# A change to a kernel

A Trainium2 kernel in raw Bass. Each change is traced through the code before it is run; then its result is given, and at the end why.

## The inputs

From the reference program:

~~~python
D_MODEL = 1024
BATCH = 1
SEQ = 256
DEPTH = 2
N_HEADS = 16
HEAD_DIM = 64
ATTN_DIM = N_HEADS * HEAD_DIM
ROT_DIM = HEAD_DIM // 4
ROPE_THETA = 500000.0
D_FF = 2816
FFN_RESIDUAL_WEIGHT = 0.5
N_A_LAYERS = DEPTH // 2
N_B_LAYERS = DEPTH - N_A_LAYERS
DILATION_PAIRS = ((128, 1), (512, 4), (2048, 16))
MOBA_BLOCK = 256
MOBA_TOPK = 3
MOBA_Q_CHUNK = 32
RMS_EPS = 1e-6
N_HEADS_2 = D_MODEL // HEAD_DIM
N_A = max(1, DEPTH // 2)
N_B = DEPTH - N_A
DECAY_LORA = 64
AAA_LORA = 64
MV_LORA = 32
GATE_LORA = 160
N_GROUPS = 4
EXP_PER_GROUP = 8
N_EXPERTS = N_GROUPS * EXP_PER_GROUP
TOP_K = 2
D_EXPERT = 512
EXPERT_BLOCK = 128
Q_BLOCK = 128
DEEPNORM_ALPHA = (2 * DEPTH) ** 0.25
DEEPNORM_BETA = (8 * DEPTH) ** -0.25
LN_EPS = 1e-5
GN_EPS = 64e-5
QK_EPS = 1e-6
_drawn_inputs = setup_inputs
def setup_inputs(seed=0):
    out = dict(first_inputs(seed))
    for name, value in second_inputs(seed + 1).items():
        if name != "x":
            out[name + "_2"] = value
    return out
def setup_inputs(seed=0):
    import zlib
    import numpy as np
    out = dict(_drawn_inputs(seed))
    spreads = {}
    factors = {'ffn1_norm': 2.936,
     'mix_norm': 4.013,
     'ffn2_norm': 3.53,
     'kv_norm': 5.969,
     'ada_b_2': 3.335,
     'rw_w1_2': 8.0,
     'rw_w2_2': 8.0,
     'rw_a0_2': 3.789,
     'rw_a1_2': 4.847,
     'rw_a2_2': 4.551,
     'rw_kk_2': 7.821,
     'rw_ka_2': 4.831,
     'rw_gn_g_2': 7.006,
     'rw_gn_b_2': 5.946,
     'kv_ada_w_2': 4.991,
     'kv_ada_b_2': 8.0,
     'kv_knorm_2': 8.0,
     'fx_qnorm_2': 8.0,
     'moe_bgrp_2': 5.873,
     'moe_bexp_2': 8.0}
    for name, (base, spread) in spreads.items():
        noise = np.random.default_rng([zlib.crc32(name.encode()), seed]).standard_normal(out[name].shape)
        drawn = base * np.exp(spread * noise) if base else spread * noise
        out[name] = __import__('jax').numpy.asarray(drawn.astype(out[name].dtype))
    for name, factor in factors.items():
        out[name] = (out[name] * factor).astype(out[name].dtype)
    return out
~~~

## The kernel

This version passes the check below. Parts that the changes do not touch are left out, as marked.

~~~python
from contextlib import ExitStack, contextmanager
import numpy as np
import concourse.bass as bass
from concourse import mybir
F32 = mybir.dt.float32
F32R = mybir.dt.float32r
I32 = mybir.dt.int32
U32 = mybir.dt.uint32
ALU = mybir.AluOpType
ACT = mybir.ActivationFunctionType
AX = mybir.AxisListType
P = 128
SEQ, D = 256, 1024
TB = SEQ // P
KC = D // P
# ... lines 16 to 20 left out
R = 6
UNIT = 2048
BANK = 512
NEG = -1.0e30
RMS_EPS = 1e-6
LN_EPS = 1e-5
# ... lines 27 to 111 left out
SPLIT = [("ffn0", 3 * NSLAB), ("qkv_a", 12), ("wo_a", 4), ("ffn1", 3 * NSLAB), ("kv_b", 8), ("ffn2", 3 * NSLAB),
         ("q_b", 4), ("wo_b", 4), ("ffn3", 3 * NSLAB), ("kv_f", 8), ("qg_f", 8), ("wo_f", 4)]
SPLIT_AT = {n: sum(k for _, k in SPLIT[:i]) for i, (n, _) in enumerate(SPLIT)}
SPLIT_NO = {n: i for i, (n, _) in enumerate(SPLIT)}
# ... lines 116 to 123 left out
PROJ_AT, PROJ_TAKES, PROJ_DONE, _b = {}, [], [], 0
_taken, _sums = {"act": 0, "dve": 0}, 0
for _name, _k, _eng in PROJ:
    PROJ_AT[_name] = _b
    _b += _k
    for _ in range(_k):
# ... lines 130 to 133 left out
TRANS = ["ffn0", "mix_a", "q_a", "k_a", "o_a", "ffn1", "kv", "k_b", "ffn2", "mix_b", "q_b", "o_b", "ffn3",
         "mix_r", "y_r", "moe0", "kv_f", "mix_f", "k_f", "q_f", "o_f", "moe1"]
ROWS = ["final_norm", "sh_m0", "sc_m0", "w0", "a0", "k_k", "k_a", "r_k", "gn_g", "gn_b", "gt_m0", "ln_g0", "ln_b0",
        "sh_f0", "sc_f0", "gt_f0", "ln_g1", "ln_b1", "sh_kv", "sc_kv", "sh_m1", "sc_m1", "gt_m1", "ln_g2", "ln_b2",
        "sh_f1", "sc_f1", "gt_f1", "ln_g3", "ln_b3"]
NROW = 6
# ... lines 140 to 146 stand in the diff
                                            "sh_m1", "sc_m1", "gt_m1", "sh_f1", "sc_f1", "gt_f1"])}
def build(nc, A, out):
    ctx = ExitStack()
    with ctx:
# ... lines 151 to 157 left out
        def sem(name):
            return ctx.enter_context(nc.semaphore(name))
        ring = sb("ring", [P, R, UNIT])
        X = sb("X", [P, TB, D])
# ... lines 162 to 164 left out
        B = [sb(f"B{i}", [P, TB, D]) for i in range(10)]
        small = sb("small", [P, 512])
        def cst(name, *shape):
            a, n = CONST_AT[name]
            v = const[:, a:a + n]
            if len(shape) == 2:
                v = v.rearrange("p (a b) -> p a b", a=shape[0])
            return v
# ... lines 173 to 175 left out
        ident = cst("ident")
        bank = [ctx.enter_context(nc.psum_tensor(f"bank{i}", [P, BANK], F32)) for i in range(8)]
        Xn = B[0]
# ... lines 179 to 210 left out
        Z = sb("Z", [P, KC, HD])
        pct = sb("pct", [P, KC, 4])
        lo = sb("lo", [P, 1024])
        def tiny(i, n):
            return small_s[:, i:i + n]
# ... lines 216 to 222 stand in the diff
        rows = sb("rows", [P, NROW, D])
        bc = [rows[:, i, :] for i in range(NROW)]
        Br = {i: twin(f"B{i}", [P, UNIT]) for i in range(10)}
        ring_r, xt_r = twin("ring", [P, R, UNIT]), twin("xt", [P, KC, SEQ])
# ... lines 227 to 237 left out
        def x_lo(k):
            t, k0 = (lo_r, 0) if k < 4 else (Br[7][:, 2 * SEQ:4 * SEQ], 4) if k < 6 else (wkx_r[:, 3 * D:3 * D + 2 * SEQ], 6)
            return t[:, (k - k0) * SEQ:(k - k0 + 1) * SEQ]
        ff_h_t = [Br[7][:, D + SEQ * i:D + SEQ * (i + 1)] for i in range(4)]
        ff_lo_t = [Br[8][:, SEQ * i:SEQ * (i + 1)] for i in range(4)]
        mod_acc = [B[9][:].rearrange("p a b -> p (a b)"), rows[:, 4:6, :].rearrange("p a b -> p (a b)")]
# ... lines 244 to 247 left out
        mods = nc.dram_tensor("mod_rows", (len(MODS), MODW), F32, kind="Internal").ap()
# ... lines 249 to 287 left out
        w_free = sem("w_free")
# ... lines 289 to 291 left out
        nm_inv = sem("nm_inv")
        nm_act = sem("nm_act")
# ... lines 294 to 301 left out
        mod_pe = sem("mod_pe")
        mod_take = sem("mod_take")
# ... lines 304 to 311 stand in the diff
        tr_dve = sem("tr_dve")
        pj_pe = sem("pj_pe")
# ... lines 314 to 317 left out
        xs_lo = sem("xs_lo")
# ... lines 319 to 398 left out
        def rk_wait(eng, who, g, name):
            s, names = {"pe": (rk_pe, RK_PE), "dve": (rk_dve, RK_DVE), "act": (rk_act, RK_ACT)}[who]
            eng.wait_ge(s[g % 2], (g // 2) * len(names) + names.index(name) + 1)
        def rk_heads(g):
            return [(2 * par + pp, par, pp, 2 * (g % 4) + pp, 2 * (2 * (g % 4) + pp) + par)
                    for par in range(2) for pp in range(2)]
        def natural(v, k):
# ... lines 406 to 411 stand in the diff
            return buf[:, :, 4 * HD * q:4 * HD * (q + 1)].rearrange("p t (h d) -> p t h d", d=HD)
        def four_wide(v):
            return v.unsqueeze(3).to_broadcast([P, TB, 4, HD])
        def quarter(q):
            return q // 2, slice(BANK * (q % 2), BANK * (q % 2 + 1)), H * (q // 2) + 8 * (q % 2)
# ... lines 417 to 426 left out
            def link(self, ins):
                self.n += 1
                ins.then_inc(self.s, 1)
                self.eng.wait_ge(self.s, self.n)
# ... lines 431 to 433 left out
        def wait_taken(eng, b):
            who, n = PROJ_TAKES[b]
            eng.wait_ge(pj_act if who == "act" else pj_dve, n)
        @block.sync
        def _(sp):
            cur = Cursor()
            for h in range(TB):
                sp.dma_start(X[:, h, :], A["x"].rearrange("(h p) d -> h p d", p=P)[h]).then_inc(x_landed[h], 16)
# ... lines 442 to 444 left out
            def load(*parts):
                slot, _, pos = cur.take(len(parts))
                sp.wait_ge(w_free, pos)
                for c0, src in parts:
                    n = int(np.prod(src.shape[1:]))
                    dst = ring[0:src.shape[0], slot, c0:c0 + n]
                    if len(src.shape) == 3:
                        dst = dst.rearrange("p (a b) -> p a b", a=src.shape[1])
                    sp.dma_start(dst, src).then_inc(w_landed[slot], 16)
# ... lines 454 to 456 left out
            def ffn(g, u, d):
# ... lines 458 to 469 left out
            def finish():
                sp.wait_ge(x_final, 1)
                sp.dma_start(out.rearrange("(h p) d -> p h d", p=P), X[:]).then_inc(done, 16)
# ... lines 473 to 514 left out
        def _(pe):
            cur = Cursor()
            owed = [0]
            pe.sem_inc(w_free, R)
            def unit():
                slot, landed, _ = cur.take()
                pe.wait_ge(w_landed[slot], landed)
                return slot
            def mm(out, lhsT, rhs, start=True, stop=True, signal=None, transpose=False, tile=None):
                if transpose:
                    ins = pe.transpose(out, lhsT, rhs)
                else:
                    ins = pe.matmul(out, lhsT, rhs, start=start, stop=stop, skip_group_check=True)
                if signal is not None:
                    ins.then_inc(signal, 1)
                elif owed[0]:
                    ins.then_inc(w_free, owed[0])
                    owed[0] = 0
            def mod_sums(r):
                pe.wait_ge(mod_done, r + 1)
                if r:
# ... lines 536 to 544 stand in the diff
                if name in MODS:
# ... lines 546 to 561 stand in the diff
                pe.wait_ge(tr_dve, 2 * TRANS_AT[name] + 2)
            def project(name, lhs, halves=TB):
                first = PROJ_AT[name]
                for b in range(first, first + PROJ_N[name]):
                    if b >= 2:
                        wait_taken(pe, b - 2)
                    for u in range(2):
                        s = unit()
                        w = ring[:, s, :].rearrange("p (k n) -> p k n", k=4)
                        for h in range(halves):
                            for k in range(4):
                                kk = 4 * u + k
                                mm(bank[2 * (b % 2) + h][:, :], lhs(kk, h), w[:, k, :], kk == 0, kk == KC - 1,
                                   signal=None if k < 3 or (u == 0 and h < halves - 1) else pj_pe if u else w_free)
                    owed[0] += 1
            def project_split(name, hi_units=hi_proj):
                first = PROJ_AT[name]
                for b in range(first, first + PROJ_N[name]):
                    if b >= 2:
# ... lines 581 to 590 stand in the diff
                                kk, o = 4 * u + k, bank[2 * (b % 2) + h][:, :]
                                mm(o, xt_r[:, kk, t], hi[:, k, :], kk == 0, False)
                                mm(o, xt_r[:, kk, t], w[:, k, :], False, False)
                                mm(o, x_lo(kk)[:, t], hi[:, k, :], False, kk == KC - 1,
                                   signal=None if k < 3 or (u == 0 and h == 0) else pj_pe if u else w_free)
# ... lines 596 to 598 left out
            def split(n, x, i):
                x += SPLIT_AT[f"ffn{n}"] + 1
                pe.wait_ge(sp_lo, x if i is None else i * 6 + x)
            def three(out, whi, wlo, xhi, xlo, start, stop, signal=None):
# ... lines 603 to 608 stand in the diff
                                  for v in (ring_r[:, sg, :], ring_r[:, su, :], hi_gate(s), hi_up(s))]
                split(n, gate_unit(s), i)
                for c in range(2):
                    q = 2 * (NSLAB * n + s) + c
                    if q >= 4:
                        pe.wait_ge(ff_h, q - 3 if i is None else i * 4 + (q - 3))
# ... lines 615 to 623 stand in the diff
                            t = slice(c * P, (c + 1) * P)
                            three(bank[4 + q % 4][:, o:o + SEQ], hi[:, k, t], w[:, k, t], xt_r[:, k, :], x_lo(k),
                                  k == 0, k == KC - 1, sig)
                owed[0] += 1
            def down(n, s, i=None):
                u = unit()
                w, hi = [v.rearrange("p (c n) -> p c n", c=2) for v in (ring_r[:, u, :], hi_down(s))]
                q0, last = 2 * (NSLAB * n + s), s == NSLAB - 1
                split(n, down_unit(s), i)
                def add(h, e, c, stop, signal):
                    q, t, d = (q0 + c) % 4, slice(h * P, (h + 1) * P), slice(e * BANK, (e + 1) * BANK)
                    o, first = bank[2 * h + e][:, :], s == 0 and c == 0
# ... lines 636 to 646 left out
                for c in range(2):
                    pe.wait_ge(ff_h, q0 + c + 1 if i is None else i * 4 + (q0 + c + 1))
                    for h in range(TB):
                        for e in range(2):
                            add(h, e, c, False, w_free if c and h and e else None)
# ... lines 652 to 658 stand in the diff
                    down(n, s)
                with cur.loop(pe, (NSLAB - 3) // 2, 6) as i:
# ... lines 661 to 664 left out
            def attention(n, Q_, K_, V_, bias=False):
                g = H // 2 * n
                for i in range(H // 2 + 2):
                    if i < H // 2:
# ... lines 669 to 671 left out
                        for t in range(TB):
                            for par in range(2):
# ... lines 674 to 676 left out
                                mm(o, Q_[q, r, t * P:(t + 1) * P], K_[q, r, 0:n_s], True, not bias,
                                   signal=at_s if t and not bias else None)
                                if bias:
# ... lines 680 to 682 left out
                                    mm(o, aug_l(par)[a, t * P:(t + 1) * P], aug_r[a, 0:n_s], False, True,
                                       signal=at_s if t else None)
# ... lines 685 to 699 left out
                    if 1 <= i <= H // 2:
# ... lines 701 to 704 left out
                        for par in range(2):
                            pe.wait_ge(at_e, 2 * (g + r) + par + 1)
                            for j in range(3):
                                c = slice(j * P, (j + 1) * P)
                                mm(bank[4 + par][:, c], PR[2 * (r % 2) + par][:, c], ident, transpose=True,
                                   signal=at_t if j == 2 else None)
            def gather(c, o):
                for k in range(2 * c, 2 * c + 2):
                    for t in range(TB):
# ... lines 714 to 716 left out
                        mm(a, Xlo[:, t, w], m_hot[:, t, :], False, t == TB - 1,
                           signal=mo_x if k % 2 and t else None)
# ... lines 719 to 736 left out
            def pair(n, j, i, first, last):
# ... lines 738 to 765 left out
                if not last:
                    if j == 0:
                        pe.wait_ge(mo_sel, n // 2 + 2 if i is None else i * 2 + (n // 2 + 2))
# ... lines 769 to 824 left out
            def moe(l):
                transposes(f"moe{l}")
                transposed(f"moe{l}")
                wait_taken(pe, PROJ_AT[("wo_r", "wo_f")[l]] + 1)
# ... lines 829 to 1006 left out
            def s_z(c):
                def step(g):
                    need(g, f"u_{c}")
                    t = slice(CH * c, CH * c + CH)
                    for i, par, pp, r, h in rk_heads(g):
# ... lines 1012 to 1014 left out
                        mm(o, rK[t, g // 4, hc], rV[t, g // 4, hc], False, True,
                           signal=rk_pe[g % 2] if i == 3 else None)
# ... lines 1017 to 1033 left out
            wait_taken(pe, PROJ_AT["qkv_a"] + 5)
# ... lines 1035 to 1061 left out
            wait_taken(pe, PROJ_AT["lora_a"] + 1)
            for h in range(TB):
                for j in range(2):
                    mm(bank[2 * h + j][:, :], cst("decay_upto"), rS[:, h, j * BANK:(j + 1) * BANK],
                       signal=rk_c if h and j else None)
            for h in range(TB):
                for k in range(KC):
                    mm(bank[4][:, 4 * k + 2 * h:4 * k + 2 * h + 2], rS[:, h, k * P:(k + 1) * P], cst("decay_of"),
                       signal=rk_c if h and k == KC - 1 else None)
            pe.wait_ge(lo_act, 4)
            for n, (j, h) in enumerate(((0, 0), (0, 1), (1, 0), (1, 1))):
# ... lines 1073 to 1076 left out
                mm(o, lo[0:32, 3 * SEQ:4 * SEQ][:, t], ring[0:32, s4, j * BANK:(j + 1) * BANK], False, True,
                   signal=lg_pe)
# ... lines 1079 to 1098 left out
            for h in range(TB):
                for k in range(KC):
                    t = slice(h * P, (h + 1) * P)
                    mm(bank[2 * (b % 2) + h][:, 0:H], f32(xt_r[:, k, t]), fx_w[:, k, :], k == 0, False)
                    mm(bank[2 * (b % 2) + h][:, 0:H], f32(x_lo(k)[:, t]), fx_w[:, k, :], False, k == KC - 1,
                       signal=pj_pe if k == KC - 1 else None)
# ... lines 1105 to 1109 left out
            wait_taken(pe, PROJ_AT["qg_f"] + 3)
# ... lines 1111 to 1121 left out
        def _(act):
            def transposes(name, dst, gain_name=None, scale=1.0):
                n = TRANS_AT[name]
                for b in range(2):
# ... lines 1126 to 1151 stand in the diff
                    for h in range(TB):
                        act.wait_ge(pj_pe, PROJ_DONE[first + j] + h + 1)
                        act.activation(dst(j, h), bank[2 * ((first + j) % 2) + h][:, :], ACT.Copy).then_inc(pj_act, 1)
# ... lines 1155 to 1160 left out
            def split(hi, back=None):
                slot, landed, pos = cur.take()
                act.wait_ge(w_landed[slot], landed)
                if back:
                    act.wait_ge(w_free, pos - back + R)
                act.activation(hi, ring[:, slot, :], ACT.Copy).then_inc(sp_hi, 1)
            def silu(n, i):
                act.wait_ge(ff_gu, n + 1 if i is None else i * 4 + (n + 1))
                if n >= 2:
                    act.wait_ge(ff_h, n - 1 if i is None else i * 4 + (n - 1))
# ... lines 1171 to 1194 left out
            def ffn(n):
                act.wait_ge(tr_pe, 4 * TRANS_AT[f"ffn{n}"] + 4)
                slab(n, 0)
                with cur.loop(act, (NSLAB - 3) // 2, 6) as i:
                    slab(n, 1, i)
                    slab(n, 2, i)
                slab(n, NSLAB - 2)
                slab(n, NSLAB - 1)
                split(hi_down(NSLAB - 1))
            def attention(n):
                g = H // 2 * n
                for i in range(H // 2 + 1):
                    if i < H // 2:
                        for par in range(2):
                            h = 2 * i + par
                            act.wait_ge(at_m, 2 * g + h + 1)
                            for t in range(TB):
                                v = PR[h % 4][:, score_cols(t)]
                                ins = act.activation(v, v, ACT.Exp, bias=at_neg[h % 4][:, t:t + 1], scale=-1.0,
                                                     accum_out=at_sum[:, t, h:h + 1])
                            ins.then_inc(at_e, 1)
                    if i >= 1:
                        r = i - 1
                        act.wait_ge(at_t, 2 * (g + r) + 1)
                        if g + r >= 1:
                            act.wait_ge(at_pv, g + r)
                        act.activation(PT[0], bank[4][:, 0:NP], ACT.Copy).then_inc(at_even, 1)
            def split_out(first, hi_units=hi_proj):
                if first:
                    split(hi_units(0), 2)
                else:
                    for x in range(1, 4):
                        split(hi_units(x % 2), 2 if x > 1 else None)
            def moe(l):
# ... lines 1229 to 1239 left out
                def packed(xe, c, o, v):
                    act.wait_ge(mo_x, v)
                    act.activation(xe[:, 2 * c:2 * c + 2, :], pair_of(o), ACT.Copy).then_inc(mo_xa, 1)
                def turned(m, o, v):
# ... lines 1244 to 1246 left out
                    act.activation(m_slot[(m // 2) % 2][:, x:x + 1], o[:, SEQ:SEQ + 1], ACT.Copy).then_inc(mo_gte, 1)
                def pair(n, j, i, last):
# ... lines 1249 to 1255 left out
                    act.activation(m_hT, bank[6][:, :], ACT.Copy).then_inc(mo_hte, 1)
# ... lines 1257 to 1259 left out
                    for d in range(2):
                        act.activation(ye_hi[:, d * BANK:(d + 1) * BANK], bank[2 + d][:, :], ACT.Copy).then_inc(mo_ye, 1)
# ... lines 1262 to 1265 left out
                act.activation(Xhi, Xn[:], ACT.Copy).then_inc(mo_hi, 1)
# ... lines 1267 to 1271 left out
                quad(n)
                with act.Fori(0, PAIRS // 4 - 1) as i:
                    quad(n + 2, i)
                    quad(n + 4, i)
                quad(n + PAIRS - 2, last=True)
                with overflowed(act, l):
                    act.wait_ge(ov_step[l], 1)
                    with act.Fori(0, N_EXP) as i:
                        for t in range(TB):
                            act.wait_ge(ov_gu[l], i * 2 + (t + 1))
                            act.activation(ov_h[t], bank[2 * t][:, :], ACT.Silu).then_inc(ov_silu[l], 1)
                        for t in range(TB):
                            act.wait_ge(ov_t[l], i * 2 + (t + 1))
# ... lines 1285 to 1297 stand in the diff
            transposes("q_a", QT, scale=-HD ** -0.5)
            transposes("k_a", KT)
            split_out(True)
            attention(0)
# ... lines 1302 to 1325 stand in the diff
            split_out(True)
            attention(1)
# ... lines 1328 to 1339 stand in the diff
            take("rwkv_v", columns(rV))
            for n, (o, i, f) in enumerate(((lo[0:64, 0:SEQ], bank[4][0:64, 0:SEQ], ACT.Tanh),
                                           (lo[0:64, SEQ:2 * SEQ], bank[5][0:64, 0:SEQ], ACT.Copy),
# ... lines 1343 to 1351 left out
            act.activation(hs_root, hs_sum, ACT.Sqrt).then_inc(rk_f, 1)
            act.wait_ge(rk_c, 2)
            act.activation(pct[:].rearrange("p k c -> p (k c)"), bank[4][:, 0:32], ACT.Exp).then_inc(rk_f, 1)
            for h in range(TB):
                for n, sc in enumerate((1.0, -1.0)):
                    for j in range(2):
                        act.activation(rE[n][:, h, j * BANK:(j + 1) * BANK], bank[2 * h + j][:, :], ACT.Exp,
                                       scale=sc).then_inc(rk_f, 1)
# ... lines 1360 to 1384 left out
            for duo in range(4):
                if duo % 2 == 0:
                    for b in range(4):
                        act.wait_ge(wt_pe, 8 * (duo // 2) + b + 1)
                        act.activation(AR[:, 2 * b:2 * b + 2, :, :].rearrange("p r x t -> p (r x t)"), bank[b][:, :],
                                       ACT.Copy).then_inc(wt_act, 1)
# ... lines 1391 to 1393 left out
                        step(g)
            act.wait_ge(gn_var, 1)
# ... lines 1396 to 1404 stand in the diff
            take_split("kv_f", columns(fK, fV))
            transposes("mix_f", xt_r)
# ... lines 1407 to 1409 left out
            act.activation(fx_z[1], fx_z[1], ACT.Exp, scale=-1.0).then_inc(fx_act, 1)
# ... lines 1411 to 1413 left out
            act.activation(hs_root, hs_sum, ACT.Sqrt).then_inc(rk_f, 1)
# ... lines 1415 to 1421 left out
            act.activation(hs_root, hs_sum, ACT.Sqrt).then_inc(rk_f, 1)
# ... lines 1423 to 1426 left out
            act.wait_ge(pj_act, PROJ_TAKES[PROJ_AT["qg_f"] + 3][1])
            act.activation(fG[:], fG[:], ACT.Sigmoid).then_inc(fx_act, 1)
            transposes("k_f", KT)
            transposes("q_f", QT, scale=-HD ** -0.5)
            split_out(True, hi_out)
# ... lines 1432 to 1440 stand in the diff
            link = ch.link
            def row(name):
                n = ROWS.index(name)
                dve.wait_ge(row_landed[n % NROW], 16 * (n // NROW + 1))
                return bc[n % NROW]
            def row_done(ins, name):
                n = ROWS.index(name)
# ... lines 1448 to 1460 left out
            def layer_norm(n, tag, Y_, proj=None, mod=None, trans=None):
                gt = row("gt_" + tag)
                st = tiny(64, 24).rearrange("p (h j s) -> p h j s", h=TB, j=2)
                mv = tiny(88, 4).rearrange("p (h s) -> p h s", h=TB)
                for j in range(2):
                    c = slice(j * BANK, (j + 1) * BANK)
                    for h in range(TB):
# ... lines 1468 to 1477 left out
                        link(dve.scalar_tensor_tensor(out=X[:, h, c], in0=X[:, h, c], scalar=ALPHA, in1=Y_[:, h, c],
                                                      op0=ALU.mult, op1=ALU.add))
                        ins = dve.bn_stats(st[:, h, j, :], X[:, h, c])
                row_done(ins, "gt_" + tag)
                for h in range(TB):
# ... lines 1483 to 1491 stand in the diff
                link(ins)
                if mod:
                    dve.wait_ge(row_mixed, n + 1)
                    run = KC if mod[0] == "f" else 1
                    sc, sh = row("sc_" + mod), row("sh_" + mod)
                    for h in range(TB):
                        ins = dve.tensor_tensor(Y_[:, h, :], X[:, h, :], sc, ALU.mult)
# ... lines 1499 to 1504 left out
                    dve.sem_inc(row_free[ROWS.index("sh_" + mod) % NROW], 1)
# ... lines 1506 to 1510 left out
            def norm_bias(n):
                b = row(f"ln_b{n}")
                for h in range(TB):
                    ins = dve.tensor_tensor(X[:, h, :], X[:, h, :], b, ALU.add)
                row_done(ins, f"ln_b{n}")
            sq = tiny(92, 4).rearrange("p (h e) -> p h e", h=TB)
            def squares(h, e):
# ... lines 1518 to 1530 stand in the diff
                n = TRANS_AT[name]
                for b in (2, 3):
# ... lines 1533 to 1539 stand in the diff
                    else:
                        ins = dve.tensor_copy(dst[:, 2 * b:2 * b + 2, :], pair_of(bank[4 + b]))
                    ins.then_inc(tr_dve, 1)
            cur = Cursor()
            def skip(n):
                for _ in range(n):
                    cur.take()
            def split(n, x, hi, i=None):
                slot, _, _ = cur.take()
                x += SPLIT_AT[n if isinstance(n, str) else f"ffn{n}"] + 1
                dve.wait_ge(sp_hi, x if i is None else i * 6 + x)
                dve.tensor_tensor(ring_r[:, slot, :], ring[:, slot, :], f32(hi), ALU.subtract).then_inc(sp_lo, 1)
            def split_units(name, hi_units):
                for x in range(1, PROJ_N[name] * 2):
                    split(name, x, hi_units(x % 2))
            def operand_lo(name, g=None):
# ... lines 1556 to 1562 stand in the diff
            def hidden(n, i):
                def v(c):
                    return c if i is None else i * 4 + c
# ... lines 1566 to 1585 left out
            def ffn(n):
# ... lines 1587 to 1601 left out
            def add_projection(name):
                first = PROJ_AT[name]
                for j in range(2):
                    for h in range(TB):
                        dve.wait_ge(pj_pe, PROJ_DONE[first + j] + h + 1)
                        x = X[:, h, j * BANK:(j + 1) * BANK]
                        dve.tensor_tensor(x, bank[2 * ((first + j) % 2) + h][:, :], x, ALU.add).then_inc(pj_dve, 1)
                        dve.wait_ge(pj_dve, PROJ_TAKES[first + j][1] - TB + h + 1)
# ... lines 1610 to 1847 left out
            wait_taken(dve, PROJ_AT["qkv_a"] + 1)
            rotate(Q, "q_a")
            wait_taken(dve, PROJ_AT["qkv_a"] + 3)
# ... lines 1851 to 1869 left out
            wait_taken(dve, PROJ_AT["kv_b"] + 1)
# ... lines 1871 to 1882 left out
            wait_taken(dve, PROJ_AT["q_b"] + 1)
# ... lines 1884 to 1887 left out
            transposes("o_b", xt_r)
# ... lines 1889 to 1891 left out
            add_projection("wo_b")
            normalise(6, "ffn3")
# ... lines 1894 to 1901 stand in the diff
                ins = dve.scalar_tensor_tensor(out=Xn[:, h, :], in0=X[:, h, :], scalar=rms_i[1][:, h:h + 1],
                                               in1=sc, op0=ALU.mult, op1=ALU.mult)
            row_done(ins, "sc_m0")
            for h in range(TB):
                ins = dve.tensor_tensor(Xn[:, h, :], Xn[:, h, :], sh, ALU.add)
            ins.then_inc(tr_src, 1)
            dve.wait_ge(tr_src, TRANS_AT["mix_r"] + 1)
            dve.sem_inc(row_free[ROWS.index("sh_m0") % NROW], 1)
# ... lines 1910 to 1915 left out
            dve.wait_ge(tr_act, 2 * TRANS_AT["mix_r"] + 2)
            dve.wait_ge(tr_dve, 2 * TRANS_AT["mix_r"] + 2)
            dve.tensor_tensor(xxT[:, :, 1:SEQ], xt[:, :, 0:SEQ - 1], xt[:, :, 1:SEQ], ALU.subtract)
            link(dve.tensor_scalar(xxT[:, :, 0:1], xt[:, :, 0:1], -1.0, None, ALU.mult))
            dve.wait_ge(mod_out[0], 16 * (len(MODS) // 2 + 1))
            for n, m in enumerate((0, 2, 3, 1, 4, 5)):
                if 2 <= n < 5:
                    dve.wait_ge(pj_pe, PROJ_DONE[PROJ_AT[("rwkv_k", "rwkv_v", "lora_w")[n - 2]]])
# ... lines 1924 to 1929 left out
            def add_row(proj, dst, name):
# ... lines 1931 to 1938 left out
                wait_taken(dve, PROJ_AT[proj] + 1)
            add_row("lora_w", rS, "w0")
            dve.engine_nop().then_inc(row_free[ROWS.index("w0") % NROW], 1)
            dve.engine_nop().then_inc(rk_z, 1)
            add_row("lora_a", rA, "a0")
            dve.engine_nop().then_inc(row_free[ROWS.index("a0") % NROW], 1)
            dve.engine_nop().then_inc(rk_z, 1)
            wait_taken(dve, PROJ_AT["rwkv_v"] + 1)
# ... lines 1947 to 2141 left out
            wait_taken(dve, PROJ_AT["kv_f"] + 1)
# ... lines 2143 to 2145 left out
            wait_taken(dve, PROJ_AT["qg_f"] + 1)
# ... lines 2147 to 2154 left out
            dve.tensor_scalar(aug_r[0:112], aug_r[0:112], cst("aug_val")[0:112], None, ALU.add).then_inc(fx_z1, 1)
# ... lines 2156 to 2170 left out
        def _(pool):
            def mod_columns(r):
# ... lines 2173 to 2177 left out
                if r > 1:
                    pool.wait_ge(mod_out[r % 2], 16 * (r // 2))
# ... lines 2180 to 2350 left out
~~~

## The check

Each version is built for the chip and then run in the instruction-level simulator with its race detector on. The run must end, and the outputs must be finite and agree with the reference within bounds. A version can fail by a data race, a semaphore race, a deadlock, NaN or inf, wrong values, a read of memory that it has not written, or a refusal by the build. The simulator fills memory that was never written with NaN and refuses most reads of bytes that still belong to an earlier tile.

## Change 1, to the kernel above

~~~diff
--- before.py
+++ after.py
@@ -140,7 +140,7 @@
 PAIRS = N_EXP // 2
 PROJ_N = {n: k for n, k, _ in PROJ}
 TRANS_AT = {n: i for i, n in enumerate(TRANS)}
-MODS = ["mix_a", "q_a", "ffn1", "kv", "mix_b", "ffn3", "mix_r"]
+MODS = ["mix_a", "q_a", "kv", "ffn2", "mix_b", "ffn3", "mix_r"]
 MODW = 2048
 NORMED = ["ffn0", "mix_a", "ffn1", "kv", "ffn2", "mix_b", "ffn3"]
 MOD_ROWS = {n: D * i for i, n in enumerate(["sh_m0", "sc_m0", "gt_m0", "sh_f0", "sc_f0", "gt_f0", "sh_kv", "sc_kv",
@@ -216,7 +216,7 @@
         small_s = sb("small_s", [P, 256])
         cs = tiny(100, KC)
         hs_sum, hs_root, hs_inv, bonus = [tiny(112 + 32 * i, 32) for i in range(4)]
-        rms_m, rms_r, rms_i = [[tiny(6 * i + 2 * j, 2) for i in range(2)] for j in range(3)]
+        rms_m, _, rms_i = [[tiny(6 * i + 2 * j, 2) for i in range(2)] for j in range(3)]
         at_neg = [tiny(16 + 2 * i, 2) for i in range(4)]
         at_sum = tiny(24, 2 * H).rearrange("p (t h) -> p t h", t=TB)
         at_inv = [tiny(i, 8).rearrange("p (t h) -> p t h", t=TB) for i in (56, 240)]
@@ -304,8 +304,6 @@
         mod_out = [sem(f"mod_out{i}") for i in range(2)]
         dve_chain = sem("dve_chain")
         act_chain = sem("act_chain")
-        rms_ms = sem("rms_ms")
-        rms_root = sem("rms_root")
         tr_src = sem("tr_src")
         tr_pe = sem("tr_pe")
         tr_act = sem("tr_act")
@@ -406,6 +404,8 @@
             return v.rearrange("p (q k) -> p q k", k=k) if k > 1 else v
         def strided(v, k):
             return v.rearrange("p (k q) -> p q k", k=k) if k > 1 else v
+        def tr_bank(name, b):
+            return bank[b if name[:3] == "ffn" else 4 + b]
         def score_cols(t):
             return slice(P * t, P + 2 * P * t)
         def four_heads(buf, q):
@@ -536,9 +536,9 @@
                     n = TRANS_AT[MODS[r]]
                     pe.wait_ge(tr_act, 2 * n)
                     pe.wait_ge(tr_dve, 2 * n)
-                for b in range(4):
-                    mm(bank[4 + b][0:1, :], cst("upto", TB, SEQ)[:, 0, SEQ - 1:SEQ], mod_acc[r % 2][:, b * BANK:(b + 1) * BANK],
-                       signal=mod_pe)
+                for c in range(MODW // P):
+                    mm(bank[7][:, c:c + 1], mod_acc[r % 2].rearrange("p (m c) -> p c m", m=P)[:, c, :], cst("upto", TB, SEQ)[:, 0, SEQ - 1:SEQ],
+                       signal=mod_pe if c == MODW // P - 1 else None)
             def transposes(name):
                 n = TRANS_AT[name]
                 src = tr_source[name]
@@ -546,16 +546,18 @@
                     mod_sums(MODS.index(name))
                 if name in NORMED:
                     pe.wait_ge(nm_act, NORMED.index(name) + 1)
+                if name == "ffn2":
+                    wait_taken(pe, PROJ_AT["kv_b"] + 3)
                 pe.wait_ge(tr_src, n + 1)
                 for b in range(4):
-                    if name in MODS:
-                        pe.wait_ge(mod_take, 4 * MODS.index(name) + b + 1)
-                    elif n:
+                    if n and name not in MODS:
                         pe.wait_ge(tr_act if b < 2 else tr_dve, 2 * (n - 1) + b % 2 + 1)
+                    if name in MODS and b == 3:
+                        pe.wait_ge(mod_take, MODS.index(name) + 1)
                     for k in (2 * b, 2 * b + 1):
                         for h in range(TB):
                             c = (k % 2) * SEQ + h * P
-                            mm(bank[4 + b][:, c:c + P], src[:, h, k * P:(k + 1) * P], ident, transpose=True,
+                            mm(tr_bank(name, b)[:, c:c + P], src[:, h, k * P:(k + 1) * P], ident, transpose=True,
                                signal=tr_pe if k % 2 and h else None)
             def transposed(name):
                 pe.wait_ge(tr_act, 2 * TRANS_AT[name] + 2)
@@ -581,10 +583,23 @@
                         wait_taken(pe, b - 2)
                     for u in range(2):
                         s = unit()
-                        if b == first:
-                            pe.wait_ge(xs_lo, 2 * SPLIT_NO[name] + u + 1)
                         pe.wait_ge(sp_lo, SPLIT_AT[name] + 2 * (b - first) + u + 1)
                         hi, w = [v.rearrange("p (k n) -> p k n", k=4) for v in (hi_units(u), ring_r[:, s, :])]
+                        if b == first and u == 0:
+                            for h in range(TB):
+                                t = slice(h * P, (h + 1) * P)
+                                for k in range(4):
+                                    o = bank[2 * (b % 2) + h][:, :]
+                                    mm(o, xt_r[:, k, t], hi[:, k, :], k == 0, False)
+                                    mm(o, xt_r[:, k, t], w[:, k, :], False, False)
+                            pe.wait_ge(xs_lo, 2 * SPLIT_NO[name] + 1)
+                            for h in range(TB):
+                                t = slice(h * P, (h + 1) * P)
+                                for k in range(4):
+                                    mm(bank[2 * (b % 2) + h][:, :], x_lo(k)[:, t], hi[:, k, :], False, False,
+                                       signal=w_free if h and k == 3 else None)
+                            pe.wait_ge(xs_lo, 2 * SPLIT_NO[name] + 2)
+                            continue
                         for h in range(TB):
                             t = slice(h * P, (h + 1) * P)
                             for k in range(4):
@@ -603,6 +618,15 @@
                 mm(out, whi, xhi, start, False)
                 mm(out, whi, xlo, False, False)
                 mm(out, wlo, xhi, False, stop, signal=signal)
+            def first_gate(n, out, hi, w):
+                t = slice(0, P)
+                for k in range(KC):
+                    mm(out, hi[:, k, t], xt_r[:, k, :], k == 0, False)
+                    mm(out, w[:, k, t], xt_r[:, k, :], False, False)
+                for k in range(KC):
+                    if k % 4 == 0:
+                        pe.wait_ge(xs_lo, 2 * SPLIT_NO[f"ffn{n}"] + k // 4 + 1)
+                    mm(out, hi[:, k, t], x_lo(k), False, k == KC - 1)
             def gate_up(n, s, i=None):
                 sg, su = unit(), unit()
                 wg, wu, hg, hu = [v.rearrange("p (k n) -> p k n", k=KC)
@@ -615,9 +639,10 @@
                     for w, hi, o in ((wg, hg, 0), (wu, hu, SEQ)):
                         if w is wu and c == 0:
                             split(n, gate_unit(s) + 1, i)
+                        if s == 0 and c == 0 and w is wg:
+                            first_gate(n, bank[4 + q % 4][:, 0:SEQ], hi, w)
+                            continue
                         for k in range(KC):
-                            if s == 0 and c == 0 and w is wg and k == 4:
-                                pe.wait_ge(xs_lo, 2 * SPLIT_NO[f"ffn{n}"] + 2)
                             sig = None
                             if k == KC - 1:
                                 sig = ff_gu if w is wu else w_free if c else None
@@ -652,7 +677,6 @@
             def ffn(n):
                 transposes(f"ffn{n}")
                 transposed(f"ffn{n}")
-                pe.wait_ge(xs_lo, 2 * SPLIT_NO[f"ffn{n}"] + 1 + n % 2)
                 gate_up(n, 0)
                 for s in range(2):
                     gate_up(n, s + 1)
@@ -1126,26 +1150,20 @@
                     act.wait_ge(tr_pe, 4 * n + b + 1)
                     if gain_name:
                         for k in (2 * b, 2 * b + 1):
-                            ins = act.activation(dst[:, k, :], bank[4 + b][:, (k % 2) * SEQ:(k % 2 + 1) * SEQ],
+                            ins = act.activation(dst[:, k, :], tr_bank(name, b)[:, (k % 2) * SEQ:(k % 2 + 1) * SEQ],
                                                  ACT.Copy, scale=gain(gain_name, k))
                     else:
                         ins = act.activation(dst[:, 2 * b:2 * b + 2, :], pair_of(bank[4 + b]), ACT.Copy, scale=scale)
                     ins.then_inc(tr_act, 1)
             def mod_row(r):
-                for b in range(4):
-                    act.wait_ge(mod_pe, 4 * r + b + 1)
-                    if b == 0:
-                        act.wait_ge(mod_pe, 4 * r + 4)
-                    act.activation(mod_acc[r % 2][0:1, b * BANK:(b + 1) * BANK], bank[4 + b][0:1, :], ACT.Copy)\
-                       .then_inc(mod_take, 1)
-                act.wait_ge(mod_take, 4 * r + 4)
-                act.dma_start(mods[r:r + 1, :], mod_acc[r % 2][0:1, :]).then_inc(mod_out[r % 2], 16)
-            def root(n):
-                act.wait_ge(rms_ms, n + 1)
-                act.activation(rms_r[n % 2], rms_m[n % 2], ACT.Sqrt).then_inc(rms_root, 1)
-                if n < len(NORMED):
-                    act.wait_ge(nm_inv, n + 1)
-                    act.activation(Xn[:, 1, :], X[:, 1, :], ACT.Copy, scale=rms_i[n % 2][:, 1:2]).then_inc(nm_act, 1)
+                act.wait_ge(mod_pe, r + 1)
+                act.activation(mod_acc[r % 2][:, 0:MODW // P], bank[7][:, 0:MODW // P], ACT.Copy).then_inc(mod_take, 1)
+                act.wait_ge(mod_take, r + 1)
+                act.dma_start(mods[r].rearrange("(p c) -> p c", p=P), mod_acc[r % 2][:, 0:MODW // P])\
+                    .then_inc(mod_out[r % 2], 16)
+            def second_half(n):
+                act.wait_ge(nm_inv, n + 1)
+                act.activation(Xn[:, 1, :], X[:, 1, :], ACT.Copy, scale=rms_i[n % 2][:, 1:2]).then_inc(nm_act, 1)
             def take(name, dst, blocks=None):
                 first = PROJ_AT[name]
                 for j in blocks or range(PROJ_N[name]):
@@ -1285,13 +1303,13 @@
                             act.activation(ov_hT[t], bank[4 + t][:, :], ACT.Copy).then_inc(ov_te[l], 1)
             act.wait_ge(in_landed, 48)
             act.activation(cs, cs, ACT.Silu).then_inc(cs_set, 1)
-            root(0)
+            second_half(0)
             transposes("ffn0", xt_r, "ffn1_0")
             ffn_first()
             ffn(0)
             split(hi_proj(0), 2)
+            second_half(1)
             mod_row(0)
-            root(1)
             transposes("mix_a", xt_r, "mix_0")
             take_split("qkv_a", columns(Q, K, V))
             mod_row(1)
@@ -1302,24 +1320,24 @@
             transposes("o_a", xt_r)
             split_out(False)
             ffn_first()
-            mod_row(2)
-            root(2)
+            second_half(2)
             transposes("ffn1", xt_r, "ffn2_0")
             ffn(1)
             split(hi_proj(0), 2)
-            mod_row(3)
-            root(3)
+            second_half(3)
+            mod_row(2)
             transposes("kv", xt_r, "kv")
             take_split("kv_b", columns(K, V))
             transposes("k_b", KT)
-            root(4)
+            second_half(4)
             act.wait_ge(tr_pe, 4 * TRANS_AT["k_b"] + 4)
             ffn_first()
+            mod_row(3)
             transposes("ffn2", xt_r, "ffn1_1")
             ffn(2)
             split(hi_proj(0), 2)
+            second_half(5)
             mod_row(4)
-            root(5)
             transposes("mix_b", xt_r, "mix_1")
             take_split("q_b", columns(Q))
             transposes("q_b", QT, scale=-HD ** -0.5)
@@ -1328,12 +1346,11 @@
             transposes("o_b", xt_r)
             split_out(False)
             ffn_first()
+            second_half(6)
             mod_row(5)
-            root(6)
             transposes("ffn3", xt_r, "ffn2_1")
             ffn(3)
             mod_row(6)
-            root(7)
             transposes("mix_r", xt)
             take("rwkv_r", columns(rR))
             take("rwkv_k", columns(rK))
@@ -1396,9 +1413,7 @@
             n = quarter(3)[2]
             act.activation(hs_root[:, n:n + 8], hs_sum[:, n:n + 8], ACT.Sqrt).then_inc(gn_root, 1)
             transposes("y_r", xt)
-            root(8)
             moe(0)
-            root(9)
             cur.skip_second_trunk()
             split(hi_proj(0))
             transposes("kv_f", xt_r)
@@ -1432,9 +1447,7 @@
             attention(2)
             transposes("o_f", xt_r)
             split_out(False, hi_out)
-            root(10)
             moe(1)
-            root(11)
         @block.vector
         def _(dve):
             ch = Chain(dve, dve_chain)
@@ -1483,9 +1496,7 @@
                     ins = dve.bn_aggr(mv[:, h, :], st[:, h, :, :].rearrange("p j s -> p (j s)"))
                 link(ins)
                 k = 8 + n
-                dve.tensor_scalar(rms_m[k % 2], mv[:, :, 1], LN_EPS, None, ALU.add).then_inc(rms_ms, 1)
-                dve.wait_ge(rms_root, k + 1)
-                link(dve.reciprocal(rms_i[k % 2], rms_r[k % 2]))
+                link(inverse_root(k, mv[:, :, 1], 1.0, LN_EPS))
                 for h in range(TB):
                     ins = dve.tensor_scalar(X[:, h, :], X[:, h, :], mv[:, h, 0:1], rms_i[k % 2][:, h:h + 1],
                                             ALU.subtract, ALU.mult)
@@ -1518,13 +1529,14 @@
                 c = slice(e * BANK, (e + 1) * BANK)
                 link(dve.tensor_tensor_reduce(Xn[:, h, c], X[:, h, c], X[:, h, c], 1.0, 0.0, ALU.mult, ALU.add,
                                               sq[:, h, e:e + 1]))
-            def mean_square(n):
+            def inverse_root(n, m, scale, eps):
+                link(dve.tensor_scalar(rms_m[n % 2], m, scale, eps, ALU.mult, ALU.add))
+                return dve.tensor_scalar(rms_i[n % 2], rms_m[n % 2], -0.5, None, ALU.mult)
+            def inverse_rms(n):
                 link(dve.tensor_tensor(rms_m[n % 2], sq[:, :, 0], sq[:, :, 1], ALU.add))
-                dve.tensor_scalar(rms_m[n % 2], rms_m[n % 2], 1.0 / D, RMS_EPS, ALU.mult, ALU.add).then_inc(rms_ms, 1)
-                dve.wait_ge(rms_root, n + 1)
+                return inverse_root(n, rms_m[n % 2], 1.0 / D, RMS_EPS)
             def normalise(n, name):
-                mean_square(n)
-                dve.reciprocal(rms_i[n % 2], rms_r[n % 2]).then_inc(nm_inv, 1)
+                inverse_rms(n).then_inc(nm_inv, 1)
                 dve.wait_ge(nm_inv, n + 1)
                 dve.tensor_scalar(Xn[:, 0, :], X[:, 0, :], rms_i[n % 2][:, 0:1], None, ALU.mult).then_inc(tr_src, 1)
             def transposes(name, dst, gain_name=None, scale=None):
@@ -1533,7 +1545,7 @@
                     dve.wait_ge(tr_pe, 4 * n + b + 1)
                     if gain_name:
                         for k in (2 * b, 2 * b + 1):
-                            ins = dve.tensor_scalar(dst[:, k, :], bank[4 + b][:, (k % 2) * SEQ:(k % 2 + 1) * SEQ],
+                            ins = dve.tensor_scalar(dst[:, k, :], tr_bank(name, b)[:, (k % 2) * SEQ:(k % 2 + 1) * SEQ],
                                                     gain(gain_name, k), None, ALU.mult)
                     elif scale:
                         ins = dve.tensor_scalar(dst[:, 2 * b:2 * b + 2, :], pair_of(bank[4 + b]), scale, None, ALU.mult)
@@ -1556,7 +1568,7 @@
                 dve.wait_ge(tr_act, 2 * TRANS_AT[name] + 2)
                 dve.wait_ge(tr_dve, 2 * TRANS_AT[name] + 2)
                 for k in range(KC):
-                    ins = dve.scalar_tensor_tensor(out=x_lo(k), in0=bank[4 + k // 2][:, k % 2 * SEQ:(k % 2 + 1) * SEQ],
+                    ins = dve.scalar_tensor_tensor(out=x_lo(k), in0=tr_bank(name, k // 2)[:, k % 2 * SEQ:(k % 2 + 1) * SEQ],
                                                    scalar=gain(g, k) if g else 1.0, in1=f32(xt_r[:, k, :]), op0=ALU.mult, op1=ALU.subtract)
                     if k % 4 == 3:
                         ins.then_inc(xs_lo, 1)
@@ -1894,8 +1906,7 @@
             transposes("ffn3", xt_r, "ffn2_1")
             operand_lo("ffn3", "ffn2_1")
             ffn(3)
-            mean_square(7)
-            link(dve.reciprocal(rms_i[1], rms_r[1]))
+            link(inverse_rms(7))
             dve.wait_ge(m0_mixed, 2)
             sc, sh = row("sc_m0"), row("sh_m0")
             for h in range(TB):
~~~

### Trace

1. Hunks in order.
- `MODS`: "ffn1" leaves and "ffn2" enters, so kv is r=2 and ffn2 is r=3.
- `rms_r` and semaphores `rms_ms`, `rms_root` are dropped.
- `tr_bank`: ffn transposes use banks 0-3, the others 4-7.
- `mod_sums`: 16 one-column matmuls into bank 7, with one `mod_pe` per r.
- PE `transposes`: `wait_taken` for ffn2, and `mod_take` only at b == 3.
- `project_split`: the low-part products of the first unit come later. `first_gate` does likewise for the first gate tile, and the `xs_lo` wait in `ffn` goes.
- ACT: `tr_bank`, a new `mod_row`, `root` replaced by `second_half`, and calls reordered.
- DVE: `inverse_root`/`inverse_rms` replace the root exchange; `tr_bank` appears in `transposes` and `operand_lo`.

2. Modulation sums: is the layout right? The lhsT is `rearrange("p (m c) -> p c m", m=P)[:, c, :]`, so element (p, m) is mod_acc[p, 16m+c] and the output is bank7[m, c]. ACT copies [128,16], and the DMA writes `mods[r].rearrange("(p c) -> p c", p=P)`, offset 16p+c. c=0, m=0 gives 0; c=7, m=64 gives 1031; c=15, m=127 gives 2047. The layout agrees. Each matmul has start=True in one bank. The Trainium skill's PSUM page says this clears bits and keeps data, so finished columns survive.

3. Could ACT overwrite mod_acc while PE reads it? ACT waits `mod_pe, r + 1`, incremented by c=15. The Trainium skill's TensorE page says matmuls finish in program order, so all 16 reads are over. The DMA waits `mod_take, r + 1`. The pool waits `mod_out[r % 2], 16 * (r // 2)`: r=2 waits 16, r=6 waits 48, one completion per earlier use of that half. Its other lines are left out. Unsignalled matmuls can now carry `owed`; release on an in-order later matmul is sound.

4. Is bank 7 free when the sums start? For r=0 the previous user is ffn0's gate tile, consumed before `down` passes `ff_h`. For q_a, n=2, the waits of 4 cover ACT and DVE evacuation of mix_a, and `project_split` waited both `xs_lo` halves. For ffn2, n=8, waits of 16 cover k_b. The transposes then wait `mod_take` before b=3 writes bank 7. For ffn2, b=3 writes bank 3, but the same wait protects bank 7 from later gate tiles.

5. Are banks 0-3 free for ffn transposes? ffn1 follows wo_a; ffn3 follows wo_b, whose `add_projection` precedes `normalise(6, "ffn3")` and its `tr_src`. ffn2 follows kv_b, whose four blocks go to ACT, and PE has `wait_taken(pe, PROJ_AT["kv_b"] + 3)`. `operand_lo` still reads banks 0-3 during the first gate, which writes bank 4 onward. Can `down` write banks 0-3 early? No: `first_gate` waits `xs_lo` to 2*SPLIT_NO+2 before finishing, and `down` follows on PE.

6. Gate banks 4-7: ffn1 starts at q=2*NSLAB; NSLAB is not printed. Prior low-part readers of these banks had been awaited by wo_a's `xs_lo` waits, and the `ff_h` wait stays. `first_gate` opens at k=0 and closes at k=7, using low parts 0-3 after the first count and 4-7 after the second. The replaced tile had sig None (c=0), so no signal is lost.

7. `project_split`, first block: for u=0 both h-banks start at k=0 and accumulate 8 products each, then 4 low products each; `signal=w_free if h and k == 3` matches the old single u=0 increment. After `xs_lo` +2, `continue` goes to u=1, which closes at kk=7 with `pj_pe` for each h. Counts agree.

8. ACT order: `second_half` is called for 0 through 6, one per NORMED name. For mix_a, `second_half(1)` precedes `mod_row(0)`; PE issues the sums without needing `nm_act`, so no cycle. For ffn2, ACT runs second_half(4), ffn_first, mod_row(3); PE's mod_sums(3) waits only for the pool and earlier evacuations. `root(7)` to `root(11)` go with the DVE waits on `rms_root`. The printed lines leave no orphan wait.

9. DVE chain hazards: the sum into `rms_m` is linked, the scaled mean is linked, and only then is `rms_i` written. `normalise` waits `nm_inv` before reading; `layer_norm` and norm 7 link the result. Ordering is sound, and `inverse_root` is bound before the calls.

10. What does the chain compute? Before, ACT took `ACT.Sqrt` and DVE took `reciprocal`: m^-0.5. Now `return dve.tensor_scalar(rms_i[n % 2], rms_m[n % 2], -0.5, None, ALU.mult)` gives -0.5*m. Is some later step a root? No: `second_half` scales X by `rms_i` directly, and so does DVE for half 0. For m=1 the factor is -0.5 instead of 1; for m=4 it is -2 instead of 0.5. Both sign and size are wrong at every norm.

11. Do the values stay finite? A row of rms s now leaves a norm at 0.5*s^3 instead of 1. The SwiGLU product is about quadratic above 1, so an FFN can respond like s^6. Gains are raised by 2.936 to 5.969. With unit-scale rows and weights near fan-in scale: ffn0 receives about 1.5, x reaches ms about 1.5, and attention with gain 4.013 brings ms near 10. ffn1 then receives 16*3.5, about 55, and adds several hundred. ms about 5e5 gives ffn2 5e8, which squares to about 1e17; ms is then 1e34 and the next norm gives 0.5*1e34*1e17, about 5e50, beyond fp32. In the second half `ALPHA` is about 1.41, so r becomes 1.41*r^3, which grows above r=0.84. Inf would then meet subtractions in score maxima or in the variance and give NaN. The weight scales are left out; small ones would leave finite wrong values.

12. Weighing: banks, semaphores and layouts close in steps 2 to 9. The certain fault is step 10, at the first norm on every schedule. Twelve cubed norms, two networks and raised gains make overflow on the way somewhat likelier than a finite wrong output. The forecast is a numerical failure, inf or NaN first, with finite wrong values as the near alternative.

Verdict before the run: it produces NaN or inf (chance of passing: 2 in 100).

### Result

The version produced NaN or inf.

~~~text
NonfiniteError: small_s has 256 nonfinite elements, 100%
~~~

## Trying a fix

Step 10 found it: `inverse_root` multiplies by -0.5 instead of raising to that power. The message's `small_s` holds `rms_m` and `rms_i`; 256 elements fit one [128, 2] statistic, wholly nonfinite, which likely comes from step 11's growth. The repair must supply the exponent.

~~~diff
--- before.py
+++ after.py
@@ -1532,5 +1532,5 @@
             def inverse_root(n, m, scale, eps):
                 link(dve.tensor_scalar(rms_m[n % 2], m, scale, eps, ALU.mult, ALU.add))
-                return dve.tensor_scalar(rms_i[n % 2], rms_m[n % 2], -0.5, None, ALU.mult)
+                return dve.tensor_scalar(rms_i[n % 2], rms_m[n % 2], -0.5, None, ALU.pow)
             def inverse_rms(n):
                 link(dve.tensor_tensor(rms_m[n % 2], sq[:, :, 0], sq[:, :, 1], ALU.add))
~~~

With `ALU.pow` the second instruction yields (mean + eps)^-0.5, the value that `ACT.Sqrt` and `reciprocal` gave, for every caller of `inverse_root`. The base is positive. Instruction count, links and semaphores stay the same. The remaining risks are a build that refuses the power operation, a small rounding difference, and a second fault in the moved banks or the modulation rows that the early stop hid. Steps 2 to 9 make the last unlikely. Chance of passing: 91 in 100.

The patched version was refused by the build.

~~~text
DOES NOT COMPILE: (TensorScalarPtr: I-11396)Source Kernel "kernel:"File "kernel.py",line 1534 [INTERNAL_ERROR] [NCC_IXCG864] ISA check failed
 6# 0x0000559019C5359B in bin/walrus_driver
[cut]
~~~

### A second try, on top of the first

The first try named the right arithmetic, but its patch fell short: the build stopped before any value was computed, so nothing shows whether another fault waits. The message, cut at its end, names `TensorScalarPtr` and line 1534. By the hunk header that starts at 1529, that is the `return` in `inverse_root`, which the try gave `ALU.pow`; the same form with `ALU.mult` had built. Likely the ISA check refuses the power operation there. A repair needs an inverse root from accepted operations. Keeping it on `dve` keeps the change's removal of the exchange through `rms_root`. Halving x + m/x from (m + 1)/2 converges to the root from above, using `reciprocal` and `scalar_tensor_tensor`; the dropped `rms_r` columns give the scratch space.

~~~diff
--- before.py
+++ after.py
@@ -217,5 +217,5 @@
         cs = tiny(100, KC)
         hs_sum, hs_root, hs_inv, bonus = [tiny(112 + 32 * i, 32) for i in range(4)]
-        rms_m, _, rms_i = [[tiny(6 * i + 2 * j, 2) for i in range(2)] for j in range(3)]
+        rms_m, rms_r, rms_i = [[tiny(6 * i + 2 * j, 2) for i in range(2)] for j in range(3)]
         at_neg = [tiny(16 + 2 * i, 2) for i in range(4)]
         at_sum = tiny(24, 2 * H).rearrange("p (t h) -> p t h", t=TB)
@@ -1532,5 +1532,11 @@
             def inverse_root(n, m, scale, eps):
                 link(dve.tensor_scalar(rms_m[n % 2], m, scale, eps, ALU.mult, ALU.add))
-                return dve.tensor_scalar(rms_i[n % 2], rms_m[n % 2], -0.5, None, ALU.pow)
+                mean, x, y = rms_m[n % 2], rms_r[n % 2], rms_i[n % 2]
+                link(dve.tensor_scalar(x, mean, 1.0, 0.5, ALU.add, ALU.mult))
+                for _ in range(20):
+                    link(dve.reciprocal(y, x))
+                    link(dve.scalar_tensor_tensor(out=y, in0=y, scalar=0.5, in1=mean, op0=ALU.mult, op1=ALU.mult))
+                    link(dve.scalar_tensor_tensor(out=x, in0=x, scalar=0.5, in1=y, op0=ALU.mult, op1=ALU.add))
+                return dve.reciprocal(y, x)
             def inverse_rms(n):
                 link(dve.tensor_tensor(rms_m[n % 2], sq[:, :, 0], sq[:, :, 1], ALU.add))
~~~

Every operation used stands elsewhere in the kernel, and each step is linked before the next. Twenty rounds suffice for means from 1e-6 to about 1e9: at most about fifteen halvings, then quadratic convergence. The scratch columns were already reserved, so no space is added. The risks are the larger `dve_chain` counts, left-out code that touches those columns, and a fault in the bank moves that neither run has reached. These weigh less than the directly restored inverse root. Chance of passing: 85 in 100.

The patched version passed the check.

The pass confirms that a true inverse root on `dve` cures the fault, and that the moved banks, modulation rows and later low-part products stand with it; the patched version was not run on a chip. The removed exchange through `rms_root` stays removed. What it gives up is brevity: each of the twelve norms gains 61 linked vector instructions. No run tested the starting value or the count of twenty rounds alone.

## Why change 1 failed

The deciding rule is arithmetic in the code: a norm scales by the inverse root of its mean, and a product with -0.5 is not a power of -0.5. Before the change `ACT.Sqrt` and `dve.reciprocal` supplied the root. The second rule is the build's: it refused the `ALU.pow` instruction. A chip executing the same operations would be harmed too: the wrong factor is in the code, not in the checker.

The trace in hindsight. Step 10 decided it, and it holds; the patched version, which changes only that arithmetic and gives it scratch space, passes.

Step 11 is an estimate on weight scales that are left out, as it says. Its example overflows when X is scaled, while the message names `small_s`; the exact spot stays open. The result settles step 11's doubt between inf and finite wrong values. Step 3 rested partly on left-out pool lines, step 6 on an unprinted `NSLAB`. The patch does not touch those parts, and the patched version passes with them.

To carry over. When a change moves a square root and reciprocal from one engine to another, put one number such as m = 4 through the new operations, then follow the size of the error through the later norms to see whether it stays finite. Check also that the build accepts the new operation on that engine.
